# A change to a kernel

A Trainium2 kernel in Tile. Each change is traced through the code before it is run; then its result is given, and at the end why.

## The inputs

From the reference program:

~~~python
D_MODEL = 1024
BATCH = 1
SEQ = 1024
DEPTH = 1
RWKV_HEADS = 8
RWKV_HEAD_DIM = 64
RWKV_WIDTH = RWKV_HEADS * RWKV_HEAD_DIM
DECAY_LORA = 64
AAA_LORA = 64
GATE_LORA = 160
RWKV_SIZES = (RWKV_WIDTH, RWKV_WIDTH, RWKV_WIDTH, DECAY_LORA, AAA_LORA, GATE_LORA)
RWKV_COLS = sum(RWKV_SIZES)
RWKV_GN_EPS = 64e-5
LRU_WIDTH = 512
LRU_BLOCKS = 8
LRU_BLOCK_DIM = LRU_WIDTH // LRU_BLOCKS
CONV_WIDTH = 4
LRU_C = 8.0
ATTN_HEAD_DIM = 64
DILATION_PAIRS = ((128, 1), (512, 4), (2048, 16))
N_GROUPS = len(DILATION_PAIRS)
HEADS_PER_GROUP = 4
ATTN_HEADS = N_GROUPS * HEADS_PER_GROUP
ATTN_WIDTH = ATTN_HEADS * ATTN_HEAD_DIM
ATTN_OUT_WIDTH = HEADS_PER_GROUP * ATTN_HEAD_DIM
BLK = 128
N_BUCKETS = 32
MAX_DISTANCE = 2048
NEG_INF = -1e30
N_BRANCHES = 3
D_FF = 4 * D_MODEL
RMS_EPS = 1e-6
IN_SIZES = (RWKV_COLS, LRU_WIDTH, LRU_WIDTH, ATTN_WIDTH, ATTN_WIDTH, ATTN_WIDTH, N_BRANCHES * D_MODEL)
D_IN = sum(IN_SIZES)
kernel_name = 'hybrid_rwkv7_rglru_dilated_attn_block'
~~~

The reference program's inputs, by name, type and shape:

~~~text
x: float32 [1, 1024, 1024]
rel_bias: float32 [32, 12]
norm_mix_g: float32 [1, 1024]
w_in: float32 [1, 1024, 8224]
rwkv_mu: float32 [1, 1824]
rwkv_w0: float32 [1, 512]
rwkv_w_up: float32 [1, 64, 512]
rwkv_a0: float32 [1, 512]
rwkv_a_up: float32 [1, 64, 512]
rwkv_g_up: float32 [1, 160, 512]
rwkv_k_k: float32 [1, 512]
rwkv_k_a: float32 [1, 512]
rwkv_r_k: float32 [1, 8, 64]
rwkv_ln_g: float32 [1, 512]
rwkv_ln_b: float32 [1, 512]
proj_a: float32 [1, 512, 1024]
conv_w: float32 [1, 4, 512]
conv_b: float32 [1, 512]
lru_wa: float32 [1, 8, 64, 64]
lru_ba: float32 [1, 512]
lru_wx: float32 [1, 8, 64, 64]
lru_bx: float32 [1, 512]
lru_lambda: float32 [1, 512]
proj_b: float32 [1, 512, 1024]
q_norm_g: float32 [1, 64]
k_norm_g: float32 [1, 64]
proj_c: float32 [1, 256, 1024]
w_out: float32 [1, 1024, 1024]
norm_mlp_g: float32 [1, 1024]
mlp_up: float32 [1, 1024, 4096]
mlp_down: float32 [1, 4096, 1024]
~~~

## The kernel

This version passes the check below. Parts that the changes do not touch are left out, as marked.

~~~python
import math
from contextlib import ExitStack, nullcontext
import numpy as np
import concourse.bass as bass
import concourse.tile as tile
from concourse import mybir
from concourse._compat import with_exitstack
F32 = mybir.dt.float32
F32R = mybir.dt.float32r
AF = mybir.ActivationFunctionType
ALU = mybir.AluOpType
AX = mybir.AxisListType
PSUM = bass.MemoryType.PSUM
DRAM = bass.MemoryType.DRAM
P = 128
T = 1024
D = 1024
KT = D // P
H = 512
DFF = 4096
RW = 512
LW = 512
KAPPA = math.exp(-0.5)
GN_EPS = 64e-5
RMS_EPS = 1e-6
NEG = -1e30
C_R, C_K, C_V, C_W, C_G = 0, 512, 1024, 1536, 1664
C_BX, C_BY, C_Q, C_KK, C_VV, C_Z = 1824, 2336, 2848, 3616, 4384, 5152
DILS = (1, 4, 8)
C_R_COLS = 320
N_BUCKETS = 32
MAX_DISTANCE = 2048
EW = 384
def _bucket(d):
    me = N_BUCKETS // 2
    d = np.maximum(d, 0)
    large = me + (
        np.log(np.maximum(d, 1).astype(np.float32) / np.float32(me))
        / np.float32(math.log(MAX_DISTANCE / me))
        * np.float32(N_BUCKETS - me)
    ).astype(np.int32)
    large = np.minimum(large, N_BUCKETS - 1)
    return np.where(d < me, d, large)
def shape_consts():
# ... lines 45 to 60 left out
    for gi, dil in enumerate(DILS):
        valid = (rel >= 0) & (rel <= 128) if gi < 2 else (rel >= 0) & (rel < 128) & (rel % 2 == 0)
        oh = np.zeros((33, EW), np.float32)
        bk = _bucket(np.maximum(rel, 0) * dil)
# ... lines 65 to 67 left out
    return g, r, a
PAR_ROWS = {}
def _par_layout():
    n = na = 0
    for name, cnt in (
        ("ng", 8), ("cw", 16), ("cb", 4), ("ba", 4), ("bx", 4), ("lam", 4), (None, 0),
        ("mur", 4), ("muk", 4), ("muv", 4), ("muw", 1), ("mug", 2), ("w0", 4), ("a0", 4), ("kk", 4), ("ka", 4),
        ("rk", 4), ("lng", 4), ("lnb", 4), ("qg", 1), ("kg", 1), ("mg", 8),
    ):
        if name is None:
            na = n
            continue
        PAR_ROWS[name] = n
        n += cnt
    return na, n
N_PAR_A, N_PAR = _par_layout()
def inv_sqrt(nc, dst, src, scale, eps, v, y, t):
    V = nc.vector
    V.tensor_scalar(v, src, scale, eps, ALU.mult, ALU.add)
    nc.scalar.activation(y, v, AF.Sqrt)
    V.reciprocal(y, y)
    V.tensor_tensor(t, y, y, ALU.mult)
    V.tensor_tensor(t, t, v, ALU.mult)
    V.tensor_scalar(t, t, -0.5, 1.5, ALU.mult, ALU.add)
    V.tensor_tensor(dst, y, t, ALU.mult)
def spread(S, dst, src):
    for h in range(2):
        s = src(h)
        n = dst.shape[1]
        S.dma_start(dst[64 * h : 64 * h + 64, :], bass.AP(tensor=s.tensor, offset=s.offset, ap=[[0, 64], [1, n]]))
@with_exitstack
def hybrid_block(ctx, tc, io, out, dbg=None):
    nc = tc.nc
    V, A, G, S, PE = nc.vector, nc.scalar, nc.gpsimd, nc.sync, nc.tensor
    dbg = dbg or {}
    cp = ctx.enter_context(tc.tile_pool(name="cp", bufs=1))
    wp = ctx.enter_context(tc.tile_pool(name="wp", bufs=1))
    dr = ctx.enter_context(tc.tile_pool(name="dr", bufs=1, space=DRAM))
    pg = ctx.enter_context(tc.tile_pool(name="pg", bufs=2, space=PSUM))
    pw = ctx.enter_context(tc.tile_pool(name="pw", bufs=1, space=PSUM))
    def psum(tag, bufs, name):
        return pw.tile([P, 512], F32, tag=tag, name=name, bufs=bufs)
    ya_d = dr.tile([RW, T], F32, name="ya_d")
    yb_d = dr.tile([LW, T], F32, name="yb_d")
    yc_d = dr.tile([P, T], F32, name="yc_d")
    eb_d = dr.tile([3, 12, EW], F32, name="eb_d")
    bias_d = dr.tile([3, 4, P, EW], F32, name="bias_d")
    ss_d = dr.tile([3, 8, T], F32, name="ss_d")
    rk_d = dr.tile([3, 64, P], F32, name="rk_d")
    cw_d = dr.tile([2, 3, 16, P], F32, name="cw_d")
    v_d = dr.tile([3, 8, P, 256], F32, name="v_d")
    qk_d = dr.tile([3, 2, 2, P, T], F32, name="qk_d")
    io = dict(io)
    io["st_d"] = dr.tile([3, 2, 32, P], F32, name="st_d")
    io["mg_d"] = [dr.tile([KT, P, T], F32, name=f"mg{b}_d") for b in range(2)]
    hpool = tc.tile_pool(name="hT", bufs=1)
    hp = hpool.__enter__()
    hh_t = hp.tile([P, KT, T], F32R, name="hh")
    hl_t = hp.tile([P, KT, T], F32R, name="hl")
    n1 = tc.tile_pool(name="n1", bufs=2)
    np1 = n1.__enter__()
    x2d = io["x"][0]
    xts = []
    def load_x(i):
        xts.append(np1.tile([P, D], F32, tag="xt", name=f"xt{i}", bufs=KT))
        S.dma_start(xts[i], x2d[i * P : (i + 1) * P, :])
    load_x(0)
    cg = cp.tile([P, 258], F32, name="cg")
    S.dma_start(cg, io["c_g"])
    for i in range(1, 4):
        load_x(i)
    ident, ones_blk, headsel = cg[:, 0:128], cg[:, 128:256], cg[:, 256:258]
    par = cp.tile([P, N_PAR], F32, name="par")
    der = cp.tile([P, 64], F32, name="der")
    sst = cp.tile([P, 3, 2, 2, 2, 8], F32, name="sst")
    V.memset(der[:, 63:64], 1.0)
    A.activation(der[:, 63:64], der[:, 63:64], AF.Sqrt)
    rows = lambda ap: ap.rearrange("o (r c) -> (o r) c", c=P)
    def load_pars(name, n0, n1, srcs, engine):
        stg = np1.tile([n1 - n0, P], F32, name=f"stg_{name}")
        V.memset(stg, 0.0)
        for key, off, ap in srcs:
            r0 = PAR_ROWS[key] - n0
            engine.dma_start(stg[r0 : r0 + ap.shape[0], off : off + ap.shape[1]], ap)
        def finish():
            pps = pg.tile([P, 512], F32, tag="g", name=f"pps_{name}")
            PE.transpose(pps[:, : n1 - n0], stg, ident[: n1 - n0, : n1 - n0])
            V.tensor_copy(par[:, n0:n1], pps[:, : n1 - n0])
        return finish
    mu = io["rwkv_mu"]
    load_pars("n", 0, 8, [("ng", 0, rows(io["norm_mix_g"]))], A)()
    lru_pars = load_pars("a", 8, N_PAR_A, [(k, 0, rows(io[n])) for k, n in (
        ("cb", "conv_b"), ("ba", "lru_ba"), ("bx", "lru_bx"), ("lam", "lru_lambda"))]
        + [("cw", 0, io["conv_w"].rearrange("o j (r c) -> (o j r) c", c=P))], G)
    def pc(key, i=0, n=P):
        return par[0:n, PAR_ROWS[key] + i : PAR_ROWS[key] + i + 1]
    def prange(key, n):
        return par[:, PAR_ROWS[key] : PAR_ROWS[key] + n]
    def omu(i, n=P):
        return der[0:n, i : i + 1]
    def tiny_rsqrt(pool, dst, src, scale, eps, shape, nm, bufs=2):
        tmp = [pool.tile(shape, F32, tag=f"rs_{t}", name=f"rs{t}_{nm}", bufs=bufs) for t in "vyt"]
        inv_sqrt(nc, dst, src, scale, eps, *tmp)
    def load_w(src, shape, nm):
        raw = wp.tile(shape, F32, tag="wraw", name=f"wr_{nm}", bufs=2)
        S.dma_start(raw, src)
        hi = wp.tile(shape, F32R, tag="whi", name=f"wh_{nm}", bufs=3)
        lo = wp.tile(shape, F32R, tag="wlo", name=f"wl_{nm}", bufs=3)
        A.copy(hi, raw)
        G.tensor_tensor(lo, raw, hi, ALU.subtract)
        return hi, lo
    def mm3(ps, pairs, first=True, last=True):
        n = len(pairs)
        for i, (lh, ll, rh, rl) in enumerate(pairs):
            PE.matmul(ps, lh, rh, start=first and i == 0, stop=False)
            PE.matmul(ps, lh, rl, start=False, stop=False)
            PE.matmul(ps, ll, rh, start=False, stop=last and i == n - 1)
    def load_cols(w2d, c0, n, nm):
        return load_w(w2d[:, c0 : c0 + n].rearrange("(k p) c -> p k c", p=P), [P, KT, n], nm)
    def gemm_pieces(w2d, c0, n, hh, hl, nm, evac, w=None):
        hi, lo = w or load_cols(w2d, c0, n, nm)
        for hf in range(2):
            ps = pg.tile([P, 512], F32, tag="g", name=f"g_{nm}_{hf}")
            mm3(ps[:n, :], [(hi[:, k, :], lo[:, k, :], hh[hf][:, k, :], hl[hf][:, k, :]) for k in range(KT)])
            evac(ps, hf)
            yield
    def norm_tile(pool, xt, nm, bufs=2):
        xn = pool.tile([P, D], F32, tag="nxn", name=f"xn_{nm}", bufs=bufs)
        ss = pool.tile([P, 1], F32, tag="nss", name=f"ss_{nm}", bufs=2)
        rs = pool.tile([P, 1], F32, tag="nrs", name=f"rs_{nm}", bufs=2)
        A.activation(xn, xt, AF.Square, accum_out=ss)
        tiny_rsqrt(pool, rs, ss, 1.0 / D, RMS_EPS, [P, 1], nm)
        V.tensor_scalar(xn, xt, rs, None, ALU.mult)
        return xn
    def norm_split(xns, gkey, hh, hl, ks, nm):
        for k in ks:
            ps = psum("w", 2, f"nt_{nm}{k}")
            for i in range(4):
                PE.transpose(ps[:, i * P : (i + 1) * P], xns[i][:, k * P : (k + 1) * P], ident)
            gcol = pc(gkey, k)
            last = A.activation(hh[:, k, :], ps, AF.Copy, scale=gcol)
            V.scalar_tensor_tensor(hl[:, k, :], ps, gcol, hh[:, k, :], ALU.mult, ALU.subtract)
        return last
    w_in = io["w_in"][0]
    hh, hl = ([t[:, :, hf * H : hf * H + H] for hf in range(2)] for t in (hh_t, hl_t))
    pieces = lambda c0, n, nm, evac, w=None: gemm_pieces(w_in, c0, n, hh, hl, nm, evac, w)
    gemm = lambda *args: [None for _ in pieces(*args)]
    def norm_half(hf):
        xns = [norm_tile(np1, xts[i], f"m{i}", 4) for i in range(4 * hf, 4 * hf + 4)]
        return norm_split(xns, "ng", hh[hf], hl[hf], range(KT), f"m{hf}")
    w0 = {(0, x): load_cols(w_in, c, P, f"w0{x}") for x, c in enumerate((C_BX, C_BY))}
    for i in range(4, KT):
        load_x(i)
    norm_half(0)
    def late_pars():
        load_pars("b", N_PAR_A, N_PAR, [("mur", 0, rows(mu[:, 0:1664])), ("mug", 0, mu[:, 1664:1824].rearrange("o (r c) -> (o r) c", c=80))]
            + [(k, 0, rows(io[n])) for k, n in (
                ("w0", "rwkv_w0"), ("a0", "rwkv_a0"), ("kk", "rwkv_k_k"), ("ka", "rwkv_k_a"), ("lng", "rwkv_ln_g"), ("lnb", "rwkv_ln_b"), ("mg", "norm_mlp_g"))]
            + [("rk", 0, io["rwkv_r_k"].rearrange("o (r h) c -> (o r) (h c)", h=2))]
            + [(k, o, io[n]) for k, n in (("qg", "q_norm_g"), ("kg", "k_norm_g")) for o in (0, 64)], S)()
        V.tensor_scalar(der[:, 0:15], prange("mur", 15), -1.0, 1.0, ALU.mult, ALU.add)
        V.tensor_scalar(der[:, 15:19], prange("kk", 4), -1.0, None, ALU.mult)
        V.tensor_scalar(der[:, 19:23], prange("ka", 4), -1.0, 1.0, ALU.mult, ALU.add)
        V.scalar_tensor_tensor(der[:, 23:24], pc("qg"), 0.125, pc("kg"), ALU.mult, ALU.mult)
        for j, key in enumerate(("w0", "a0", "ka", "kk")):
            V.tensor_scalar(der[:, 24 + 4 * j : 28 + 4 * j], prange(key, 4), 0.5, None, ALU.mult)
    if "no_lru" not in dbg:
        lru(tc, io, dbg, pieces, psum, pc, der, yb_d, lambda: norm_half(1), w0, lru_pars)
        bias_tiles(tc, io, psum, eb_d, bias_d)
    else:
        norm_half(1)
        lru_pars()
        bias_tiles(tc, io, psum, eb_d, bias_d)
    late_pars()
    if "hT" in dbg:
        S.dma_start(dbg["hT"][0], hh_t.bitcast(F32))
        S.dma_start(dbg["hT"][1], hl_t.bitcast(F32))
    n1.__exit__(None, None, None)
    with tc.tile_pool(name="vp", bufs=1) as vp:
        values = attn_values(tc, io, hh_t, hl_t, load_w, mm3, pg, vp, v_d)
        qks = attn_qk(tc, pieces, vp, pg, qk_d, cg, sst, ss_d, rk_d)
        if "no_rwkv" not in dbg:
            rwkv(tc, io, dbg, gemm, pieces, psum, pc, omu, der, cg, ya_d, tiny_rsqrt, values, qks)
        for f in (values, qks):
            for _ in f:
                pass
    ths, yc, pws = {}, [], []
    def load_pc(m):
        raw = wp.tile([P, 2, 256], F32, tag="wraw", name=f"p2r{m}", bufs=2)
        S.dma_start(raw, io["proj_c"][0][:, m * P : (m + 2) * P].rearrange("(k p) c -> p k c", p=P))
        wh = gt.tile([P, 2, 256], F32R, tag="pwh", name=f"p2h{m}", bufs=1)
        wl = gt.tile([P, 2, 256], F32R, tag="pwl", name=f"p2l{m}", bufs=1)
        A.copy(wh, raw)
        G.tensor_tensor(wl, raw, wh, ALU.subtract)
        return wh, wl
    gt_p = tc.tile_pool(name="gt", bufs=1)
    gt = gt_p.__enter__()
    gy = gt
    gy_p = tc.tile_pool(name="gy", bufs=1)
    gy2 = gy_p.__enter__()
    zs = gate_c_z(tc, pieces, gt, ths)
    def fills():
        yield from gate_ab(tc, io, pieces, pg, gt, gy2, wp, ya_d, yb_d, load_w, mm3)
        for cc in range(2):
            yc.append([gt.tile([P, T], F32R, tag=t, name=f"{t}2{cc}", bufs=2) for t in ("yh", "yl")])
        raw = wp.tile([P, T], F32, tag="wraw", name="yr2", bufs=2)
        S.dma_start(raw, yc_d)
        A.copy(yc[0][0], raw)
        V.tensor_tensor(yc[0][1], raw, yc[0][0], ALU.subtract)
        pws.append(load_pc(0))
        for _ in range(4):
            next(zs)
            yield
    fill = fills() if "mixers_only" not in dbg else iter(())
    if "no_attn" not in dbg:
        attention(tc, io, dbg, psum, der, cg, yc_d, yc, bias_d, sst, rk_d, cw_d, v_d, qk_d, fill)
    for _ in fill:
        pass
    gy_p.__exit__(None, None, None)
    if "mixers_only" in dbg:
        gt_p.__exit__(None, None, None)
        hpool.__exit__(None, None, None)
        return
    mp = tc.tile_pool(name="mh", bufs=1, side="right")
    mhp = mp.__enter__()
    mhi, mlo = ([[mhp.tile([P, H], F32R, name=f"{nm}{k}{hf}") for hf in range(2)] for k in range(KT)] for nm in ("mhi", "mlo"))
    last = gates_c(tc, io, psum, gt, zs, ths, mhi, mlo, yc, load_pc, pws[0], mm3)
    gt_p.__exit__(None, None, None)
    hpool.__exit__(None, None, None)
    tail(tc, io, last, dbg, psum, pg, mp, mhi, mlo, load_w, mm3, gemm_pieces, norm_tile, norm_split, out)
def attn_values(tc, io, hh, hl, load_w, mm3, pg, wp, v_d):
    nc = tc.nc
    A, S = nc.scalar, nc.sync
    w_in = io["w_in"][0]
    for g, dil in enumerate(DILS):
        wv = [load_w(w_in[512 * q : 512 * q + 512, C_VV + 256 * g : C_VV + 256 * g + 256].rearrange("(k p) c -> p k c", p=P),
                     [P, 4, 256], f"wv{g}{q}") for q in range(2)]
        sub = lambda t, k: t[:, k, :].rearrange("p (i r) -> p r i", r=dil)
        for s in range(8):
            if dil == 1:
                sel = lambda t, k: t[:, k, s * P : (s + 1) * P]
            elif dil == 4:
                sel = lambda t, k: sub(t, k)[:, s // 2, (s % 2) * P : (s % 2 + 1) * P]
            else:
                sel = lambda t, k: sub(t, k)[:, s, :]
            ps = pg.tile([P, 512], F32, tag="g", name=f"v{g}{s}")
            mm3(ps[:, 0:256], [(sel(hh, k), sel(hl, k), wv[k // 4][0][:, k % 4, :], wv[k // 4][1][:, k % 4, :]) for k in range(KT)])
            vo = wp.tile([P, H], F32, tag="vo", name=f"vo{g}{s}", bufs=4)
            A.copy(vo[:, 0:256], ps[:, 0:256])
            S.dma_start(v_d[g, s], vo[:, 0:256])
            yield
def attn_qk(tc, pieces, wp, pg, qk_d, cg, sst, ss_d, rk_d):
    nc = tc.nc
    V = nc.vector
    ident = cg[:, 0:128]
    hsel = wp.tile([P, 2], F32R, name="hsel")
    nc.gpsimd.tensor_copy(hsel, cg[:, 256:258])
    for g in range(3):
        for cc in range(2):
            for x, c0 in ((0, C_Q), (1, C_KK)):
                def ev(ps, hf, g=g, cc=cc, x=x):
                    dil = DILS[g]
                    n = H // dil
                    zo = wp.tile([P, dil, n], F32, tag="vo", name=f"zo{g}{cc}{x}{hf}", bufs=4)
                    nc.scalar.copy(zo.rearrange("p r i -> p i r"), ps.rearrange("p (i r) -> p i r", r=dil))
                    nc.sync.dma_start(qk_d[g, x, cc].rearrange("p (r i) -> p r i", r=dil)[:, :, hf * n : hf * n + n], zo)
                    sqh = wp.tile([P, H], F32R, tag="vo", name=f"zqh{g}{cc}{x}{hf}", bufs=4)
                    sql = wp.tile([P, H], F32R, tag="vo", name=f"zql{g}{cc}{x}{hf}", bufs=4)
                    sq = wp.tile([P, H], F32, tag="vo", name=f"zsq{g}{cc}{x}{hf}", bufs=4)
                    zf = zo.rearrange("p r i -> p (r i)")
                    nc.scalar.activation(sqh, zf, AF.Square)
                    nc.vector.tensor_tensor(sq, zf, zf, ALU.mult)
                    nc.gpsimd.tensor_tensor(sql, sq, sqh, ALU.subtract)
                    ps = pg.tile([P, 512], F32, tag="g", name=f"zss{g}{cc}{x}{hf}")
                    nc.tensor.matmul(ps[0:2, :], hsel, sqh, start=True, stop=False)
                    nc.tensor.matmul(ps[0:2, :], hsel, sql, start=False, stop=True)
                    nc.vector.tensor_copy(sq[0:2, :], ps[0:2, :])
                    o = ss_d[g, 4 * cc + 2 * x : 4 * cc + 2 * x + 2, :].rearrange("h (r i) -> h r i", r=dil)
                    nc.sync.dma_start(o[:, :, hf * n : hf * n + n], sq[0:2, :].rearrange("h (r i) -> h r i", r=dil))
                yield from pieces(c0 + 256 * g + P * cc, P, f"z{x}{g}{cc}", ev)
        tmp = wp.tile([64, 4, P], F32, tag="vo", name=f"rq{g}", bufs=4)
        r = tmp[:, 0, :]
        nc.sync.dma_start(r, ss_d[g].rearrange("c (s t) -> (c s) t", t=P))
        inv_sqrt(nc, r, r, 1.0 / 64, RMS_EPS, *(tmp[:, i, :] for i in range(1, 4)))
        nc.sync.dma_start(rk_d[g], r)
        ps = pg.tile([P, 512], F32, tag="g", name=f"rkt{g}")
        nc.tensor.transpose(ps[:, 0:64], r, ident[0:64, 0:64])
        V.tensor_copy(sst[:, g, :, :, :, :].rearrange("p c x h s -> p (c x h s)"), ps[:, 0:64])
def rwkv(tc, io, dbg, gemm, pieces, psum, pc, omu, der, cg, ya_d, tiny_rsqrt, values, qks):
    nc = tc.nc
    V, A, G, S, PE = nc.vector, nc.scalar, nc.gpsimd, nc.sync, nc.tensor
    ident, ones_blk, headsel = cg[:, 0:128], cg[:, 128:256], cg[:, 256:258]
    half = [slice(0, 64), slice(64, 128)]
    with tc.tile_pool(name="rc", bufs=1) as rc, tc.tile_pool(name="rf", bufs=2) as rf, tc.tile_pool(
        name="ru", bufs=2
    ) as ru, tc.tile_pool(name="rt", bufs=2) as rt, tc.tile_pool(name="rd", bufs=2, space=DRAM) as rd:
        cr = rc.tile([P, C_R_COLS], F32, name="cr")
# ... lines 365 to 370 left out
        rst = rc.tile([P, 256], F32, name="rst")
        V.memset(rst, 1.0)
        V.memset(rst[:, 0::64], 0.0)
        wau = rc.tile([P, RW], F32, name="wau")
        S.dma_start(wau[0:64, :], io["rwkv_w_up"][0])
        S.dma_start(wau[64:128, :], io["rwkv_a_up"][0])
        gu = rc.tile([80, 2, RW], F32, name="gu")
        S.dma_start(gu, io["rwkv_g_up"][0].rearrange("(j p) c -> p j c", p=80))
        uvts = [rc.tile([P, 2, 2, 2, 64], F32, name=f"uvt{b}") for b in range(2)]
        x32ts = [rc.tile([P, 2, P], F32, name=f"x32t{b}") for b in range(2)]
        ltos = [rc.tile([P, 2, P], F32, name=f"lto{b}") for b in range(2)]
        for t in (*uvts, *x32ts, *ltos):
            G.memset(t, 0.0)
        zl = rc.tile([P, 16], F32, name="zl")
        def shift_evac(dst, mui, mucol, n, zi):
            def ev(ps, hf):
                f = dst(hf)
                A.activation(f, ps[:n, :], AF.Copy, scale=omu(mui, n))
                V.scalar_tensor_tensor(f[:, 1:H], ps[:n, 0 : H - 1], mucol, f[:, 1:H], ALU.mult, ALU.add)
                if hf == 0:
                    V.tensor_copy(zl[:n, zi : zi + 1], ps[:n, H - 1 : H])
                else:
                    V.scalar_tensor_tensor(f[:, 0:1], zl[:n, zi : zi + 1], mucol, f[:, 0:1], ALU.mult, ALU.add)
            return ev
        wa = rc.tile([P, T], F32, name="wa")
        xg = rc.tile([80, 2, T], F32, name="xg")
        def lora():
            gemm(C_W, P, "xwa", shift_evac(lambda hf: wa[:, hf * H : hf * H + H], 12, pc("muw"), P, 12))
            for j in range(2):
                gemm(C_G + 80 * j, 80, f"xg{j}",
                     shift_evac(lambda hf, j=j: xg[:, j, hf * H : hf * H + H], 13 + j, pc("mug", j, 80), 80, 13 + j))
            for hf in range(2):
                sl = slice(hf * H, hf * H + H)
                A.activation(wa[0:64, sl], wa[0:64, sl], AF.Tanh)
                A.activation(xg[:, :, sl], xg[:, :, sl], AF.Sigmoid)
        fs, pins, dpins = {}, [], []
        def stream(nm, p):
            c0, mi = {"k": (C_K, 4), "r": (C_R, 0), "v": (C_V, 8)}[nm]
            def dst(hf):
                f = rf.tile([P, H], F32, tag=f"f{nm}", name=f"f{nm}{p}{hf}", bufs=4 if nm == "v" else 2)
                fs[(nm, p, hf)] = f
                return f
            return pieces(c0 + P * p, P, f"{nm}{p}", shift_evac(dst, mi + p, pc("mu" + nm, p), P, mi + p))
# ... lines 414 to 416 left out
        def phase_a(n):
# ... lines 418 to 422 left out
            t512 = lambda tag, bufs=1: ru.tile([P, H], F32, tag=tag, name=f"{tag}_{u}", bufs=bufs)
# ... lines 424 to 439 left out
            rn2 = ru.tile([P, 4, 2], F32, tag="rn2", name=f"rn2_{u}")
# ... lines 441 to 450 left out
            wc = ru.tile([P, 8], F32, tag="wc", name=f"wc_{u}")
            V.tensor_copy(wc, en.rearrange("p (c t) -> p c t", t=64)[:, :, 63])
            ar = ru.tile([P, 4, 4, 64], F32, tag="ar", name=f"ar_{u}")
            bk = ru.tile([P, 4, 4, 64], F32, tag="bk", name=f"bk_{u}")
# ... lines 455 to 458 left out
            lt = ru.tile([P, 2, 4, 64], F32, tag="lt", name=f"lt_{u}")
# ... lines 460 to 467 left out
            x16t = ru.tile([P, 8, 64], F32, tag="x16t", name=f"x16t_{u}")
            G.tensor_tensor(x16t, lt.rearrange("p h i t -> p (h i) t"), m_b.unsqueeze(1).to_broadcast([P, 8, 64]), ALU.mult)
            lc = ru.tile([P, 8, 16], F32, tag="lc", name=f"lc_{u}", bufs=1)
            V.tensor_reduce(lc, x16t.rearrange("p m (b t) -> p m t b", t=16), AX.X, ALU.add)
            ltd = rd.tile([8, 8, 16, 16], F32, tag="ltd", name=f"ltd_{u}")
            S.dma_start(ltd.rearrange("m b s t -> (b s) m t"), lc)
            gs = ru.tile([64, 16, 16], F32, tag="gs", name=f"gs_{u}", bufs=1)
            S.dma_start(gs.rearrange("p s t -> p (s t)"), ltd.rearrange("m b s t -> (m b) (s t)"))
            gx = ru.tile([64, 16, 16], F32, tag="gx", name=f"gx_{u}", bufs=1)
            gt = ru.tile([64, 64], F32, tag="gt", name=f"gt_{u}", bufs=1)
# ... lines 478 to 485 left out
            gxd = rd.tile([8, 8, 16, 16], F32, tag="gxd", name=f"gxd_{u}")
            S.dma_start(gxd.rearrange("m b s t -> (m b) (s t)"), gx.rearrange("p s t -> p (s t)"))
            xc = ru.tile([P, 8, 16], F32, tag="lc", name=f"xc_{u}", bufs=1)
# ... lines 489 to 492 left out
            units[n] = dict(rn2=rn2, wc=wc, ar=ar, bk=bk, lt=lt, x16t=x16t, xc=xc, x16=ru.tile([P, 8, 64], F32, tag="x16", name=f"x16_{u}"), fv=fv,
                            ysb=ru.tile([P, 4, 2, 64], F32, tag="ysb", name=f"ysb_{u}"),
                            st=ru.tile([P, 4, 2, 6], F32, tag="st", name=f"st_{u}", bufs=1),
                            mv=ru.tile([P, 4, 2, 2], F32, tag="mv", name=f"mv_{u}", bufs=1))
        def phase_a2(n):
            d = units[n]
            x16t, xc, x16 = d["x16t"], d["xc"], d["x16"]
            with tc.issue_after(dpins[-1].ins) if dpins else nullcontext():
                V.tensor_tensor(x16t.rearrange("p m (b t) -> p m b t", t=16), xc.unsqueeze(2).to_broadcast([P, 8, 4, 16]),
                                m_b.rearrange("p (b t) -> p b t", t=16).unsqueeze(1).to_broadcast([P, 8, 4, 16]), ALU.mult)
                V.transpose(x16.rearrange("p m t -> p (m t)"), x16t.rearrange("p m t -> p (m t)"))
        def phase_b(n, i, state):
# ... lines 505 to 512 left out
            PE.transpose(pt[:, 384:512], d["fv"][:, ti], ident)
            pins.append(mm)
            rz = rt.tile([P, 2, 2, 64], F32, tag="rz", name=f"rz_{w}")
            A.copy(rz[:, :, 1, :], v2(pt[:, 0:128]))
            bkt = rt.tile([P, 2, P], F32, tag="bkt", name=f"bkt_{w}")
# ... lines 518 to 521 left out
            ws = rt.tile([P, 2, 2, P], F32, tag="ws", name=f"ws_{w}")
            for h in range(2):
                hs = half[h]
                pw_ = psum("w", 2, f"wm_{w}{h}")
                for c in range(2):
                    PE.matmul(pw_[:, c * P : (c + 1) * P], bk[hs, i, 2 * c : 2 * c + 2, :].rearrange("p x t -> p (x t)"),
                              ar[hs, i, 1:3, :] if c == 0 else ar[hs, i, 0::3, :], start=True, stop=True)
                V.tensor_tensor(ws[:, h, :, :], v2(pw_[:, 0:256]), m_w.unsqueeze(1).to_broadcast([P, 2, P]), ALU.mult)
            lto = ltos[(4 * n + i) % 2]
# ... lines 531 to 537 left out
            qq = rt.tile([P, 2, 64], F32, tag="qq", name=f"qq_{w}", bufs=1)
# ... lines 539 to 555 left out
            z1 = rt.tile([P, 2, 2, 64], F32, tag="z1", name=f"z1_{w}", bufs=1)
# ... lines 557 to 564 left out
            for h in range(2):
                for c in range(2):
                    r = half[1 - c]
                    o = uvt[r, h, c, :, :].rearrange("p x d -> p (x d)")
                    if c == 0:
                        A.activation(o, pz[r, P * h : P * h + P], AF.Copy, scale=rn2[r, i, h : h + 1])
                    else:
                        V.tensor_scalar(o, pz[r, P * h : P * h + P], rn2[r, i, h : h + 1], None, ALU.mult)
            pb = [psum(f"ac{h}", 1, f"ac_{w}{h}") for h in range(2)]
# ... lines 574 to 578 left out
            rs = rt.tile([P, 2, P], F32, tag="rs", name=f"rs_{w}", bufs=1)
            dpins.append(V.tensor_tensor(v2(rs[:, 1, :]), v2(pb[1][:, 256:384]), i64.unsqueeze(1).to_broadcast([P, 2, 64]), ALU.add))
            V.tensor_tensor(rs[:, 0, :], pb[0][:, 256:384], ar[:, i, 2:4, :].rearrange("p c t -> p (c t)"), ALU.add)
            for c in range(2):
# ... lines 583 to 588 left out
                ns = rt.tile([P, 64], F32, tag="state", name=f"s_{w}{c}", bufs=3)
# ... lines 590 to 602 left out
        def phase_c(n):
            d = units.pop(n)
            p, hf = n // 2, n % 2
            u = f"{p}{hf}"
            sl = slice(hf * H, hf * H + H)
            cs = slice(p * P, (p + 1) * P)
            ysb, mv = d["ysb"], d["mv"]
            rk = ru.tile([P, H], F32, tag="sq", name=f"rk_{u}", bufs=1)
            for c in range(2):
                V.scalar_tensor_tensor(v44(rk)[:, :, c, :], d["ar"][:, :, 2 + c, :], pc("rk", p), d["bk"][:, :, 3 * c, :], ALU.mult, ALU.mult)
            ps = psum("w", 2, f"bo_{u}")
            PE.matmul(ps, ones_blk, rk, start=True, stop=True)
            ya = ru.tile([P, H], F32, tag="ec", name=f"ya_{u}", bufs=1)
            V.tensor_tensor(ya, ps, d["fv"], ALU.mult)
            rstd = ru.tile([P, 8], F32, tag="rstd", name=f"rstd_{u}", bufs=1)
            tiny_rsqrt(ru, rstd, mv.rearrange("p i h s -> p (i h) s")[:, :, 1], 1.0, GN_EPS, [P, 8], f"gn{u}")
            pt = psum("w", 2, f"yt_{u}")
            for i in range(4):
                for h in range(2):
                    V.tensor_scalar(ysb[:, i, h, :], ysb[:, i, h, :], mv[:, i, h, 0:1], rstd[:, 2 * i + h : 2 * i + h + 1],
                                    ALU.subtract, ALU.mult)
                PE.transpose(pt[:, i * P : (i + 1) * P], ysb[:, i, :, :].rearrange("p h d -> p (h d)"), ident)
            V.scalar_tensor_tensor(ya, pt, pc("lng", p), ya, ALU.mult, ALU.add)
            ps = psum("w", 2, f"g_{u}")
            for j in range(2):
                PE.matmul(ps, gu[:, j, cs], xg[:, j, sl], start=j == 0, stop=j == 1)
            V.scalar_tensor_tensor(ya, ya, pc("lnb", p), ps, ALU.add, ALU.mult)
            S.dma_start(ya_d[cs, sl], ya)
        def streams(p):
            for nm in "krv":
                yield from stream(nm, p)
        def take(it, n):
            for _ in range(n):
                next(it, None)
        lora()
        take(streams(0), 7)
        phase_a(0)
        phase_a2(0)
        st = None
        for n in range(8):
            p = n // 2
            if n % 2 == 0:
                st = None
                nxt = streams(p + 1) if p < 3 else iter(())
            for i in range(4):
                st = phase_b(n, i, st)
                if i == 0 and n < 7:
                    phase_a(n + 1)
                if i == 1 and n > 0:
                    phase_c(n - 1)
                if i == 1 and n < 7:
                    phase_a2(n + 1)
                if n % 2 == 0 and p < 3:
                    take(nxt, (2, 1, 2, 2)[i])
                else:
                    if n < 6:
                        take(values, 2)
                    take(qks, 1 if n < 6 or i % 2 == n % 2 else 2)
        phase_c(7)
        with tc.issue_after(pins[-1].ins):
            take(qks, 2)
        if "ya" in dbg:
            for p in range(4):
                S.dma_start(dbg["ya"][p * P : (p + 1) * P, :], ya_d[p * P : (p + 1) * P, :])
def lru(tc, io, dbg, pieces, psum, pc, der, yb_d, second_half, w0, lru_pars):
    nc = tc.nc
    V, A, G, S, PE = nc.vector, nc.scalar, nc.gpsimd, nc.sync, nc.tensor
    with tc.tile_pool(name="lc", bufs=1) as lc, tc.tile_pool(name="lu", bufs=2) as lu:
        zxs, gels, its = {}, {}, {}
        def start(c, x):
            if x == 0:
                zx = zxs[c] = lu.tile([P, T + 3], F32, tag="zx", name=f"zx{c}", bufs=2)
                V.memset(zx[:, 0:3], 0.0)
                its[(c, 0)] = pieces(C_BX + P * c, P, f"bx{c}", lambda ps, hf: A.copy(zx[:, 3 + hf * H : 3 + hf * H + H], ps), w0.get((c, 0)))
            else:
                gel = gels[c] = lu.tile([P, T], F32, tag="gel", name=f"gel{c}", bufs=2)
                its[(c, 1)] = pieces(C_BY + P * c, P, f"by{c}",
                                     lambda ps, hf: A.activation(gel[:, hf * H : hf * H + H], ps, AF.Gelu_apprx_tanh), w0.get((c, 1)))
        for key in ((0, 0), (0, 1), (1, 0)):
            start(*key)
            next(its[key])
        last = second_half()
        lru_pars()
        wg = {}
        for key in ("wa", "wx"):
            w = lc.tile([P, 4, P], F32, name=f"lru_{key}")
            G.memset(w, 0.0)
            src = io[f"lru_{key}"][0].rearrange("(c h) i j -> h i c j", h=2)
            for h in range(2):
                S.dma_start(w[64 * h : 64 * h + 64, :, 64 * h : 64 * h + 64], src[h])
            wg[key] = w
        tl = lambda nm: lc.tile([P, 4], F32, name=f"lt_{nm}")
        lam = tl("lam")
        for i in range(4):
            V.tensor_copy(lam[:, i : i + 1], pc("lam", i))
        e, s, s2, q, sp = tl("e"), tl("s"), tl("s2"), tl("q"), tl("sp")
        V.scalar_tensor_tensor(e, lam, -1.0, lam, ALU.mult, ALU.max)
        with tc.issue_after(last.ins):
            A.activation(e, e, AF.Exp, scale=-1.0)
        V.tensor_scalar(s, e, 2.0, None, ALU.add)
        V.reciprocal(s, s)
        V.tensor_tensor(s, s, e, ALU.mult)
        V.tensor_tensor(s2, s, s, ALU.mult)
        V.memset(q, 1.0 / 19.0)
        for k in range(17, 0, -2):
            V.tensor_tensor(q, q, s2, ALU.mult)
            V.tensor_scalar(q, q, 1.0 / k, None, ALU.add)
        V.tensor_tensor(q, q, s, ALU.mult)
        V.tensor_scalar(sp, lam, -1.0, 0.0, ALU.mult, ALU.max)
        V.scalar_tensor_tensor(sp, q, 2.0, sp, ALU.mult, ALU.add)
        spp, spn = tl("spp"), tl("spn")
        V.tensor_scalar(spp, sp, 8.0, None, ALU.mult)
        V.tensor_scalar(spn, sp, -8.0, None, ALU.mult)
        for c in range(4):
# ... lines 717 to 722 left out
            xc = lu.tile([P, T], F32, tag="xc", name=f"xc{c}", bufs=1)
# ... lines 724 to 727 left out
            for key, bk in (("wa", "ba"), ("wx", "bx")):
                gt[key] = lu.tile([P, T], F32, tag="g" + key, name=f"g{key}{c}", bufs=1)
# ... lines 730 to 734 left out
            th = lu.tile([P, T], F32, tag="th", name=f"th{c}", bufs=1)
            A.activation(th, gt["wa"], AF.Tanh, scale=spp[:, c : c + 1])
            aa = lu.tile([P, T], F32, tag="laa", name=f"laa{c}", bufs=1)
# ... lines 738 to 747 left out
            yb = lu.tile([P, T], F32, tag="yb", name=f"yb{c}", bufs=1)
# ... lines 749 to 752 left out
def attention(tc, io, dbg, psum, der, cg, yc_d, yc, bias_d, sst, rk_d, cw_d, v_d, qk_d, fill):
    nc = tc.nc
    V, A, G, S, PE = nc.vector, nc.scalar, nc.gpsimd, nc.sync, nc.tensor
    ident, headsel = cg[:, 0:128], cg[:, 256:258]
    gcol = der[:, 23:24]
    with tc.tile_pool(name="ac", bufs=1) as ac, tc.tile_pool(name="au", bufs=2) as au:
        zt, rqks, vts, biases, stats, ogs, pins = {}, {}, {}, {}, {}, {}, []
        def load(cc, g):
            for x in range(2):
                z = zt[(cc, g, x)] = au.tile([P, T], F32, tag=f"z{x}", name=f"z{x}_{g}{cc}", bufs=2)
                S.dma_start(z, qk_d[g, x, cc])
        def prep(cc, g):
            u = f"{g}{cc}"
            bias = biases[(cc, g)] = au.tile([P, 2, 256], F32, tag="bias", name=f"bias{u}", bufs=2)
# ... lines 767 to 770 left out
            for hf in range(2):
                rb = au.tile([P, H], F32, tag="bc", name=f"rb{u}{hf}")
# ... lines 773 to 775 left out
            stats[(cc, g)] = au.tile([P, 2, 2, 8], F32, tag="stat", name=f"stat{u}", bufs=4)
        def tiles(cc, g, sp, po):
# ... lines 778 to 780 left out
            bias, stat = biases[(cc, g)], stats[(cc, g)]
            los = [0 if (dil == 1 and s > 0) or (dil == 4 and s % 2 == 1) else 128 for s in (2 * sp, 2 * sp + 1)]
            for h in range(2):
                hs = slice(64 * h, 64 * h + 64)
                pl = psum("s", 2, f"l{u}{sp}{h}")
                lg = au.tile([P, 2, 256], F32, tag="lg", name=f"lg{u}{sp}{h}")
                nm = au.tile([P, 2], F32, tag="nm", name=f"nm{u}{sp}{h}")
                for q in range(2):
                    s, lo = 2 * sp + q, los[q]
                    mm = PE.matmul(pl[:, 256 * q + lo : 256 * q + 256], q_[hs, s * P : (s + 1) * P],
                              kn[hs, s * P + lo - 128 : (s + 1) * P], start=True, stop=True)
                    V.scalar_tensor_tensor(lg[:, q, lo:256], pl[:, 256 * q + lo : 256 * q + 256], rqk[:, 8 * h + s : 8 * h + s + 1],
                                           bias[:, h, lo:256], ALU.mult, ALU.add)
                pins.append(mm)
                if los[0] == los[1]:
                    V.tensor_reduce(stat[:, 0, h, 2 * sp : 2 * sp + 2], lg[:, :, los[0] : 256], AX.X, ALU.max)
                else:
                    for q in range(2):
                        V.tensor_reduce(stat[:, 0, h, 2 * sp + q : 2 * sp + q + 1], lg[:, q, los[q] : 256], AX.X, ALU.max)
# ... lines 800 to 804 left out
                ptS = au.tile([P, 2, 2, P], F32, tag="ptS", name=f"ptS{u}{sp}{h}")
# ... lines 806 to 809 left out
                if los[0] == los[1]:
                    b0 = los[0] // 128
                    A.copy(ptS[:, :, b0:2, :], p4[:, :, b0:2, :])
                else:
                    for q in range(2):
                        b0 = los[q] // 128
# ... lines 816 to 823 left out
        def combine_rows(cc, g):
# ... lines 825 to 827 left out
            st32 = au.tile([32, P], F32, tag="st32", name=f"st32{g}{cc}", bufs=1)
            V.tensor_copy(st32, ps[0:32, 0:P])
            S.dma_start(io["st_d"][g, cc], st32)
            for x in range(2):
                t = rows[(cc, g, x)] = ac.tile([16, P], F32, tag=f"row{g}{x}", name=f"row{g}{x}{cc}")
# ... lines 833 to 836 left out
        def combine(cc):
            E = V if cc else G
# ... lines 839 to 841 left out
            small = lambda nm: ac.tile([16, P], F32, tag=nm, name=f"{nm}{cc}")
# ... lines 843 to 846 left out
            for g in range(3):
                c = row[(0, 0)] if g == 0 else small(f"cw{g}")
                E.tensor_tensor(as_nat(c, g), nat(row[(g, 0)], g), as_nat(mx, g), ALU.subtract)
                A.activation(c, c, AF.Exp)
                cw.append(c)
            den = mx
            for g in range(3):
                E.tensor_tensor(as_nat(t, g) if g else den, as_nat(cw[g], g) if g else cw[0], nat(row[(g, 1)], g) if g else row[(0, 1)], ALU.mult)
                if g > 0:
                    E.tensor_tensor(den, den, t, ALU.add)
# ... lines 857 to 860 left out
            for hf in range(2):
                sl = slice(hf * H, hf * H + H)
                y = ac.tile([P, H], F32, tag="y", name=f"yc{cc}{hf}")
                for g, dil in enumerate(DILS):
                    cb = au.tile([P, H], F32, tag="bc", name=f"cb{cc}{hf}{g}")
# ... lines 866 to 868 left out
                    else:
                        t = au.tile([P, H], F32, tag="lg", name=f"yt{cc}{hf}{g}")
# ... lines 871 to 873 left out
                if cc == 0:
                    S.dma_start(yc_d[:, sl], y)
                elif yc:
                    A.copy(yc[1][0][:, sl], y)
                    V.tensor_tensor(yc[1][1][:, sl], y, yc[1][0][:, sl], ALU.subtract)
# ... lines 879 to 882 left out
        def filler(n, lag=6):
            nonlocal owed
            owed += n
            while owed >= 1:
                owed -= 1
                with tc.issue_after(pins[-lag].ins) if len(pins) >= lag else nullcontext():
                    next(fill, None)
        load(*units[0])
# ... lines 891 to 893 left out
        for n, (cc, g) in enumerate(units):
            ogs[(cc, g)] = ac.tile([P, T], F32, tag=f"og{g}", name=f"og{g}{cc}", bufs=2 if g == 0 else 1)
            vt = vts[(cc, g)] = au.tile([P, 8, P], F32, tag="vt", name=f"vt{g}{cc}", bufs=1)
            S.dma_start(vt, v_d[g, :, :, cc * P : (cc + 1) * P].rearrange("s p c -> p s c"))
            for sp in range(4):
# ... lines 899 to 901 left out
                V.tensor_copy(ogs[(cc, g)][:, sp * 256 : (sp + 1) * 256], po[:, 0:256])
                if sp == 0 and n > 0 and n + 1 < 6:
                    load(*units[n + 1])
                if sp == 1 and n + 1 < 6:
                    prep(*units[n + 1])
                if sp == 2 and n == 3:
                    combine(0)
            combine_rows(cc, g)
        filler(7, 1)
        combine(1)
def bias_tiles(tc, io, psum, eb_d, bias_d):
    nc = tc.nc
    V, S, PE = nc.vector, nc.sync, nc.tensor
    with tc.tile_pool(name="eb", bufs=1) as ab:
        ce = ab.tile([33, 3 * EW], F32, name="ce")
        S.dma_start(ce, io["c_e"])
        rb = ab.tile([33, 12], F32, name="rb")
        nc.gpsimd.memset(rb, 1.0)
        S.dma_start(rb[0:32, :], io["rel_bias"])
        eb = ab.tile([12, 3, EW], F32, name="eb")
# ... lines 922 to 929 left out
def gate_ab(tc, io, pieces, pg, gt, gy2, wp, ya_d, yb_d, load_w, mm3):
    nc = tc.nc
    V, A, G, S = nc.vector, nc.scalar, nc.gpsimd, nc.sync
    steps = [(b, m) for b in (1, 0) for m in range(KT)]
    ys, wts, ths = {}, {}, {}
    def z_steps(b, m):
        def ev(ps, hf):
            th = ths[(b, m, hf)] = gt.tile([P, H], F32, tag="th", name=f"th{b}{m}{hf}", bufs=4)
            A.activation(th, ps, AF.Tanh, scale=0.5)
        yield from pieces(C_Z + b * D + m * P, P, f"zg{b}{m}", ev)
    def load_y(b):
        for k in range(4):
            raw = wp.tile([P, T], F32, tag="wraw", name=f"yr{b}{k}", bufs=2)
            S.dma_start(raw, (yb_d if b else ya_d)[k * P : (k + 1) * P, :])
            pool = gt if k < 2 else gy2
            h = pool.tile([P, T], F32R, tag="yh", name=f"yh{b}{k}", bufs=2)
            l = pool.tile([P, T], F32R, tag="yl", name=f"yl{b}{k}", bufs=2)
            A.copy(h, raw)
            (G if k % 2 else V).tensor_tensor(l, raw, h, ALU.subtract)
            ys[(b, k)] = (h, l)
    def proj_steps(b, m):
        if m % 2 == 0:
            w = io["proj_b" if b else "proj_a"][0][:, m * P : (m + 2) * P]
            wts[b] = load_w(w.rearrange("(k p) c -> p k c", p=P), [P, 4, 256], f"p{b}{m}")
        if m == 0:
# ... lines 955 to 957 left out
        for hf in range(2):
            sl = slice(hf * H, hf * H + H)
            th = ths.pop((b, m, hf))
            if b == 0:
                tb = gt.tile([P, H], F32, tag="tb", name=f"tb{m}{hf}", bufs=2)
                S.dma_start(tb, io["mg_d"][0][m, :, sl])
            ps = pg.tile([P, 512], F32, tag="g", name=f"pj{b}{m}{hf}")
# ... lines 965 to 975 left out
def gate_c_z(tc, pieces, gt, ths):
    for m in range(KT):
        def ev(ps, hf):
            th = ths[(m, hf)] = gt.tile([P, H], F32, tag="th", name=f"th2{m}{hf}", bufs=4)
            tc.nc.scalar.activation(th, ps, AF.Tanh, scale=0.5)
        yield from pieces(C_Z + 2 * D + m * P, P, f"zg2{m}", ev)
def gates_c(tc, io, psum, gt, zs, ths, mhi, mlo, yc, load_pc, pw, mm3):
    nc = tc.nc
    V, A, G, S = nc.vector, nc.scalar, nc.gpsimd, nc.sync
    for m in range(KT):
        if m % 2 == 0:
            wh, wl = pw if m == 0 else load_pc(m)
        ms = slice((m % 2) * P, (m % 2 + 1) * P)
        for hf in range(2):
            sl = slice(hf * H, hf * H + H)
            th = ths.pop((m, hf))
            tb = gt.tile([P, H], F32, tag="tb", name=f"tb2{m}{hf}", bufs=2)
            last = S.dma_start(tb, io["mg_d"][1][m, :, sl])
# ... lines 994 to 1001 left out
def tail(tc, io, last, dbg, psum, pg, mh_pool, mhi, mlo, load_w, mm3, gemm_pieces, norm_tile, norm_split, out):
    nc = tc.nc
    V, A, G, S = nc.vector, nc.scalar, nc.gpsimd, nc.sync
    x2d, outd = io["x"][0], out[0]
    with tc.tile_pool(name="x2", bufs=1) as xp:
        x2 = xp.tile([P, 8, D], F32, name="x2")
# ... lines 1008 to 1010 left out
        hh, hl = ([xp.tile([P, KT, H], F32R, name=f"{nm}0")] for nm in ("hh2", "hl2"))
        n2 = tc.tile_pool(name="n2", bufs=2)
        np2 = n2.__enter__()
        xns = {}
        for n in range(4):
# ... lines 1016 to 1018 left out
            for i in range(8):
                ps = psum("s", 2, f"wo{n}{i}") if i % 2 else pg.tile([P, 512], F32, tag="g", name=f"wo{n}{i}")
# ... lines 1021 to 1023 left out
                if n == 3:
                    xns[i] = norm_tile(np2, x2[:, i, :], f"f{i}", 8)
                    if i in (5, 6):
                        norm_split([xns[q] for q in range(4)], "mg", hh[0], hl[0], range(4 * i - 20, 4 * i - 16), "f0")
        mh_pool.__exit__(None, None, None)
        if "x2" in dbg:
            for i in range(8):
                S.dma_start(dbg["x2"][i * P : (i + 1) * P, :], x2[:, i, :])
        with tc.tile_pool(name="h2", bufs=1, side="right") as h2:
            hh.append(h2.tile([P, KT, H], F32R, name="hh21"))
            hl.append(h2.tile([P, KT, H], F32R, name="hl21"))
            def second_half():
                norm_split([xns[q] for q in range(4, 8)], "mg", hh[1], hl[1], range(KT), "f1")
                n2.__exit__(None, None, None)
            second_half()
            with tc.tile_pool(name="wd", bufs=1) as wd, tc.tile_pool(name="mu", bufs=2) as mu:
                us = {}
                def up(f):
                    uh = mu.tile([P, T], F32R, tag="uh", name=f"uh{f}", bufs=4)
                    ul = mu.tile([P, T], F32R, tag="ul", name=f"ul{f}", bufs=4)
                    def ev(ps, hf):
                        sl = slice(hf * H, hf * H + H)
                        r = mu.tile([P, H], F32, tag="r", name=f"r{f}{hf}")
                        A.activation(r, ps, AF.Relu)
                        A.activation(uh[:, sl], r, AF.Square)
                        V.tensor_tensor(r, r, r, ALU.mult)
                        G.tensor_tensor(ul[:, sl], r, uh[:, sl], ALU.subtract)
                    [None for _ in gemm_pieces(io["mlp_up"][0], f * P, P, hh, hl, f"up{f}", ev)]
                    us[f] = (uh, ul)
                def down(c):
                    ws = []
                    for f in (2 * c, 2 * c + 1):
                        raw = wd.tile([P, D], F32, tag="draw", name=f"dr{f}", bufs=2)
                        S.dma_start(raw, io["mlp_down"][0][f * P : (f + 1) * P, :])
                        h = wd.tile([P, D], F32R, tag="dhi", name=f"dh{f}", bufs=4)
                        l = wd.tile([P, D], F32R, tag="dlo", name=f"dl{f}", bufs=4)
                        A.copy(h, raw)
                        G.tensor_tensor(l, raw, h, ALU.subtract)
                        ws.append((h, l))
                    for i in range(8):
                        ts_ = slice(i * P, (i + 1) * P)
# ... lines 1065 to 1078 left out
_INS = ['x', 'rel_bias', 'norm_mix_g', 'w_in', 'rwkv_mu', 'rwkv_w0', 'rwkv_w_up', 'rwkv_a0', 'rwkv_a_up', 'rwkv_g_up',
# ... lines 1080 to 1082 left out
def kernel(**inputs):
# ... lines 1084 to 1089 left out
    for name, a in given.items():
        arrays[f"in_{name}_dram"] = a
        io[name] = nc.dram_tensor(f"in_{name}_dram", a.shape, mybir.dt.from_np(a.dtype), kind="ExternalInput").ap()
    out = nc.dram_tensor("out_0_dram", (1, T, D), F32, kind="ExternalOutput").ap()
# ... lines 1094 to 1098 left out
~~~

## The check

Each version is built for the chip and then run in the instruction-level simulator with its race detector on. The run must end, and the outputs must be finite and agree with the reference within bounds. A version can fail by a data race, a semaphore race, a deadlock, NaN or inf, wrong values, a read of memory that it has not written, or a refusal by the build. The simulator fills memory that was never written with NaN and refuses most reads of bytes that still belong to an earlier tile. Tile gives a tile its slot at its first write; tiles of one tag take their slots in the order in which the code first writes them, while other ready work may be reordered; a deadlock over slots is found when the kernel is built. The race detector takes semaphore waits and drains, with what follows from them, as order. Queue order serves between TensorE's matmuls and transposes, except in the row-tile case below; on another engine it does not order a compute instruction's write after an earlier compute instruction's read, whatever the distance. It also counts as data races, when nothing orders them, two engines on one PSUM bank and 32-partition quadrant, reads included; two matmuls from different row tiles of one tiling mode into one bank and quadrant; and two Pool instructions in which different Q7 cores both read or both write the same 16 partitions, the cores being counted from each operand's start partition. A wait on an engine's compute instruction covers its earlier compute instructions. Most reads of SBUF or PSUM bytes last written under another tensor's name are refused, padding included.

## Change 1, to the kernel above

~~~diff
--- before.py
+++ after.py
@@ -120,6 +120,9 @@
     io = dict(io)
     io["st_d"] = dr.tile([3, 2, 32, P], F32, name="st_d")
     io["mg_d"] = [dr.tile([KT, P, T], F32, name=f"mg{b}_d") for b in range(2)]
+    n_w, w3 = [0], []
+    w3p = tc.tile_pool(name="w3", bufs=1, side="right")
+    w3.append(w3p.__enter__())
     hpool = tc.tile_pool(name="hT", bufs=1)
     hp = hpool.__enter__()
     hh_t = hp.tile([P, KT, T], F32R, name="hh")
@@ -171,8 +174,10 @@
     def load_w(src, shape, nm):
         raw = wp.tile(shape, F32, tag="wraw", name=f"wr_{nm}", bufs=2)
         S.dma_start(raw, src)
-        hi = wp.tile(shape, F32R, tag="whi", name=f"wh_{nm}", bufs=3)
-        lo = wp.tile(shape, F32R, tag="wlo", name=f"wl_{nm}", bufs=3)
+        n_w[0] += 1
+        pool, bufs = (w3[-1], 1) if w3 and n_w[0] % 3 == 0 else (wp, 2)
+        hi = pool.tile(shape, F32R, tag="whi", name=f"wh_{nm}", bufs=bufs)
+        lo = pool.tile(shape, F32R, tag="wlo", name=f"wl_{nm}", bufs=bufs)
         A.copy(hi, raw)
         G.tensor_tensor(lo, raw, hi, ALU.subtract)
         return hi, lo
@@ -243,6 +248,8 @@
         S.dma_start(dbg["hT"][0], hh_t.bitcast(F32))
         S.dma_start(dbg["hT"][1], hl_t.bitcast(F32))
     n1.__exit__(None, None, None)
+    w3.pop()
+    w3p.__exit__(None, None, None)
     with tc.tile_pool(name="vp", bufs=1) as vp:
         values = attn_values(tc, io, hh_t, hl_t, load_w, mm3, pg, vp, v_d)
         qks = attn_qk(tc, pieces, vp, pg, qk_d, cg, sst, ss_d, rk_d)
@@ -260,6 +267,7 @@
         A.copy(wh, raw)
         G.tensor_tensor(wl, raw, wh, ALU.subtract)
         return wh, wl
+    w3.append(ctx.enter_context(tc.tile_pool(name="w4", bufs=1, side="right")))
     gt_p = tc.tile_pool(name="gt", bufs=1)
     gt = gt_p.__enter__()
     gy = gt
@@ -655,9 +663,12 @@
                 if n % 2 == 0 and p < 3:
                     take(nxt, (2, 1, 2, 2)[i])
                 else:
-                    if n < 6:
-                        take(values, 2)
-                    take(qks, 1 if n < 6 or i % 2 == n % 2 else 2)
+                    if n < 6 and i < 2:
+                        take(values, 4)
+                    elif n < 6:
+                        take(qks, 2)
+                    else:
+                        take(qks, 1 if i % 2 == n % 2 else 2)
         phase_c(7)
         with tc.issue_after(pins[-1].ins):
             take(qks, 2)
~~~

### Trace

1. The diff by hunk.
- Hunk 1: adds counter `n_w`, list `w3`, and a right-side SBUF pool "w3" opened before `hT`.
- Hunk 2: `load_w` counts calls. Every third call, while `w3` is non-empty, takes tags `whi`/`wlo` from `w3[-1]` with one slot. All others take them from `wp`, now with 2 slots instead of 3.
- Hunk 3: pops and closes "w3" after `n1.__exit__`, before `vp` opens.
- Hunk 4: opens "w4" on the right through `ctx` before `gt`, for the rest of the kernel.
- Hunk 5: on odd n below 6, `values` advances 4 at i=0 and 4 at i=1, and `qks` advances 2 at i=2 and 2 at i=3. For n of 6 and 7 the `qks` counts are respelled.

2. Pool nesting. "w3" opens before `hT` and closes while `hT` is still open. Is that out of order? The two sit on different sides. The unchanged `mp` (right) is likewise opened after `gt` and outlives it, and it closes inside the left pool "x2". On the right alone the order is w3 open, w3 close, w4 open, mp open, mp close, h2 open, h2 close, w4 close by `ctx`. That nests, so sides do not tangle.

3. Space. One slot of `whi` is [P,8,128] or [P,4,256] in F32R, 4096 bytes per partition, and `wlo` is the same. `wp` shrinks by 8192 bytes. "w3" or "w4" adds 8192 bytes, for the front part and from the gates to the end. During RWKV neither is open, so the total falls by 8192 bytes. No phase grows.

4. First loads. `w0` makes calls 1 (bx0) and 2 (by0), both in `wp`. `start(1,0)` followed by `next` makes call 3 (bx1), where 3 % 3 == 0, so it goes to "w3". All three generators stop after half 0, because `second_half()` runs before their half 1. Three live pairs against 2 + 1 slots fit exactly.

5. Later LRU loads: calls 4 to 8 are by1, bx2, by2, bx3, by3 in some order. The consuming lines 717 to 722 are left out. Any three consecutive calls contain exactly one multiple of 3, so they need one "w3" slot and two `wp` slots. A window of three that retires in issue order therefore fits as it did in three common slots. Nothing printed shows another order.

6. RWKV, with `w3` empty: `if w3 and ...` is false, so `w3[-1]` is not evaluated and every load uses `wp` with two slots. `attn_values` holds two pairs (`wv`, q=0,1) for all eight s steps. Does any other load fall inside a group? Each generator is run by hand below.

7. `lora()` runs three complete gemms, one pair live at a time. `take(streams(0), 7)` consumes 6 yields and ends the generator. At n=0 `nxt` advances 2, 1, 2, 2: k both halves, r half 0, r half 1 with v half 0, v half 1 and the end. At most one stream pair is unfinished, and none remains when n=1 begins.

8. n=1: i=0 takes `values` s=0..3, which loads two pairs, and i=1 takes s=4..7. The generator stops at the yield after s=7, so group 1 is not loaded yet. The last `mm3` on the pairs is already traced. i=2 takes two `qks` yields, one complete piece with one load, and i=3 takes another. The first `qks` load thus follows the final use of group 0 in code, and its slot can be released. The printed parts of `phase_a`, `phase_a2` and `phase_c` call no `load_w`; the remaining lines of `phase_a` are left out.

9. n=2 runs streams with no half-used `qks` pair, since 4 yields are two full pieces. n=3 repeats step 8 with group 1, and n=5 with group 2. `values` totals 24 yields, all of them. The original interleaving of 2 and 1 would need a third pair; the new one never holds `wv` together with a `qks` pair.

10. n=6 enters the else branch, because `p < 3` fails. `qks` takes 1,2,1,2, and n=7 takes 2,1,2,1. The total is 12 + 6 + 6 = 24. The closing `take(qks, 2)` under `issue_after` runs the g=2 tail and ends, as before. When a take crosses a piece border, the old piece's half 1 is traced before the next load, so two slots suffice.

11. Tag "vo" (4 slots) and PSUM tag "g" (2 slots). `ev` needs `zo`, `sqh`, `sq`, `sql`: four tiles, each of whose predecessors finishes with a DMA or matmul already in code. Moving whole steps adds no tile that lives across yields. `hsel` is written by `tensor_copy` at the first `next(qks)`, before its matmuls. At n=5, i=2 the g=0 tail reads `ss_d[0]` after all its writing DMAs in code, and dependency tracking supplies the wait.

12. Counter at the gates: LRU 8, lora 3 (11), streams 12 (23), values 6 (29), qks 12 (41). The first gate load is call 42, a multiple of 3, so it goes to "w4".

13. `proj_steps` loads a pair at even m and keeps it in `wts[b]` for m and m+1, while z pieces load. Can a long-lived pair sit in "w4" and block a z? Each two m values cost two z loads and one projection load, three calls, so residues repeat. If z(1,0) leads as call 42, the next two calls are z(1,1) and p(1,0) in either order, both `wp`. z(1,2) is call 45 in "w4", whose z(1,0) is spent. Calls 46 and 47 are p(1,2) and z(1,3), needing p(1,0) and z(1,1) retired, which holds once projection m=1 is complete. One `b` costs 12 calls, so the b=0 half keeps the phase. The interleaving lines 965 to 975 are left out; this is consistent with, not proved by, the printed lines.

14. After 24 gate calls (42 to 65), `next(zs)` four times makes calls 66 ("w4") and 67 (`wp`), both complete. The six remaining z pieces follow; `load_pc` uses `gt` tags. In `tail` the loads of `wo` are left out, but up to three consecutive live calls fit. `up` loads one pair per f and drains it.

15. Operands: `A.copy` and `G.tensor_tensor` write the same SBUF shapes and dtypes in another pool. GpSimd touches no PSUM. `hi` and `lo` are fully written under their new names before any matmul. Bytes of closed "w3" that "w4" reuses are rewritten whole before reading.

16. Weighing. The riskiest spot is the two-slot `wp` while `values` holds two pairs. It closes with `take(values, 4)` at i of 0 and 1, which ends a group before `take(qks, 2)`. What remains open is the hidden order in `gate_ab` and `lru`, where a held pair could block a slot at build. The residue count speaks against that. The forecast is a pass.

Verdict before the run: it passes the check (chance of passing: 84 in 100).

### Result

The version passed the check.

## Why change 1 passed

A near version deadlocked:

~~~text
DeadlockException: Deadlock detected!
Tile wr_k2_3554 (needed by I-3555, InstDMACopy from kernel.py::176) is waiting for a slot of tag 'wraw' of pool 'wp' (bufs=2); all of that tag's slots are held by wr_z000_3072, wr_z100_3255.
Tile wh_z000_3074 (needed by I-3076, InstTensorCopy from kernel.py::181) is waiting for a slot of tag 'whi' of pool 'wp' (bufs=2); all of that tag's slots are held by wh_wv10_2933, wh_wv11_2939.
Tile gx_21_5239 (needed by I-5241, InstMemset from kernel.py::486) is waiting for a slot of tag 'gx' of pool 'ru' (bufs=1); all of that tag's slots are held by gx_20_4256.
[cut]
~~~

From that version to this one:

~~~diff
--- before.py
+++ after.py
@@ -665,5 +665,5 @@
                 else:
                     if n < 6 and i < 2:
-                        take(values, 4 + i)
+                        take(values, 4)
                     elif n < 6:
                         take(qks, 2)
~~~

The tightest place is `wp`, whose `whi` and `wlo` now have two slots during RWKV, while `attn_values` holds two pairs across its eight steps. A `qks` piece needs another pair, so it fits only between groups.

`take(values, 4)` at i=0 and i=1 of an odd n below 6 makes eight steps, exactly one group. The generator stops at the yield after s=7, before the next group loads. The four `qks` steps that follow are two whole pieces, so none is half-used when streams or values resume.

The near version has `take(values, 4 + i)`, nine steps at n=1. The ninth loads `wv10` and `wv11`, and then the first `qks` piece asks for a pair. The message says so: `wh_z000` waits on `whi`, held by `wh_wv10` and `wh_wv11`. Their remaining matmuls stand in code after that piece's. The `wraw` wait follows: `wr_z000` cannot be released before the copy into `wh_z000`. The `gx` wait is likely downstream.

The deciding rule, that a tile waits for a slot until its holders are released and that build-time ordering can cycle, comes from the message and the stated Tile behaviour. In the starting kernel, three slots held both value pairs plus one `qks` pair.

On a chip. No chip run of this version is shown, and a pass in the simulator leaves that open.

The trace in hindsight. The forecast was right. Steps 8 and 9 decided it: eight value steps end group 0 before `qks` loads, and 24 value yields in all go in three such blocks. Recounted and correct: 8192 bytes saved in RWKV, 24 `qks` yields, 41 loads before the gates, call 42 in "w4".

One detail of step 11 is inexact: the last readers of a `zo` tile in the code are the ScalarE `Square` and the VectorE multiply, not a DMA or a matmul. They too stand in the code before the next piece, so the conclusion holds.

Steps 5, 8, 13 and 14 lean on left-out lines of `lru`, the phases, `gate_ab` and `tail`. The pass settles that no slot cycle arises there, though the exact load order in step 13 stays unprinted.

To carry over. When a tag loses a slot, count the tiles each suspended generator still holds at every hand-over, and check that step counts end on a group boundary before another generator loads from the same tag.
